# A change to a kernel

A Trainium2 kernel in raw Bass. Each change is traced through the code before it is run; then its result is given, and at the end why.

## The inputs

From the reference program:

~~~python
D_MODEL = 1024
BATCH = 1
SEQ = 512
DEPTH = 2
DEC_BATCH = 8
DEC_SEQ = 1
PAST_LEN = 1024
PAGE_SIZE = 128
N_MIXERS = 2
N_SWA_LAYERS = (DEPTH + 1) // 2
N_SSM_LAYERS = DEPTH // 2
HEAD_DIM = 64
N_HEADS = D_MODEL // HEAD_DIM
N_KV_HEADS = 4
GQA_GROUP = N_HEADS // N_KV_HEADS
WINDOW = 128
ATTN_BLOCK = WINDOW
CACHE_WIN = min(WINDOW, PAST_LEN)
PROMPT_WIN = min(WINDOW, SEQ)
SSM_GROUP = 16
N_SSM_GROUPS = D_MODEL // SSM_GROUP
SSM_STATE = 64
D_FF = 2816
CONV_W = 3
RMS_EPS = 1e-6
DT_MIN = 1e-3
DT_MAX = 1e-1
kernel_name = "swa_sink_s5_convffn_hybrid_step"
F32 = jnp.float32
~~~

The reference program's inputs, by name, type and shape:

~~~text
x_prompt: float32 [1, 512, 1024]
x_sample: float32 [8, 1, 1024]
cache_k: float32 [1, 8, 128, 4, 64]
cache_v: float32 [1, 8, 128, 4, 64]
state_ssm_re: float32 [1, 8, 64, 64]
state_ssm_im: float32 [1, 8, 64, 64]
state_conv: float32 [2, 8, 2, 5632]
norm_mix: float32 [2, 1024]
norm_ffn: float32 [2, 1024]
w_qkv: float32 [1, 1024, 1536]
w_o: float32 [1, 1024, 1024]
q_norm: float32 [1, 64]
k_norm: float32 [1, 64]
sinks: float32 [1, 16]
ssm_a_re: float32 [1, 64, 64]
ssm_a_im: float32 [1, 64, 64]
ssm_log_dt: float32 [1, 64]
ssm_b_re: float32 [1, 64, 64, 16]
ssm_b_im: float32 [1, 64, 64, 16]
ssm_c_re: float32 [1, 64, 16, 64]
ssm_c_im: float32 [1, 64, 16, 64]
ssm_d: float32 [1, 1024]
w_glu: float32 [1, 1024, 2048]
w_up: float32 [2, 1024, 5632]
conv_w: float32 [2, 3, 5632]
conv_b: float32 [2, 5632]
w_down: float32 [2, 2816, 1024]
~~~

## The kernel

This version passes the check below. Parts that the changes do not touch are left out, as marked.

~~~python
import math
from contextlib import ExitStack
import concourse.bass as bass
from concourse import mybir
ALU = mybir.AluOpType
ACT = mybir.ActivationFunctionType
AX = mybir.AxisListType
F32 = mybir.dt.float32
F32R = mybir.dt.float32r
BF16 = mybir.dt.bfloat16
P = 128
D, SEQ, NS = 1024, 512, 8
TOK = SEQ + NS
HALF = TOK // 2
KT = D // P
FF, F2 = 2816, 5632
NPAIR = FF // P // 2
HEADS, HD, KVH = 16, 64, 4
QK = (HEADS + KVH) // 2
NB = SEQ // P
GROUPS, GC, ST = 64, 16, 64
CH = 8
NC = SEQ // CH
GP = GROUPS // 2
JQ = 4
NJ = GP // JQ
# ... lines 27 to 31 left out
STAGES = [("qkv", "wqkv", 0, 12, KT), ("wo", "wo", 0, 8, KT)]
# ... lines 33 to 43 left out
INFO = {s[0]: s for s in STAGES}
# ... lines 45 to 54 left out
def trunk_program(nc, i, o):
    with ExitStack() as ctx:
        sems = {}
        def sem(name):
            if name not in sems:
                sems[name] = ctx.enter_context(nc.semaphore(name))
            return sems[name]
        cur = [(nc.sbuf_base + 63) // 64 * 64]
        def place(name, cols, dt=F32, at=None):
            size = (cols * (2 if dt == BF16 else 4) + 31) // 32 * 32
            off = cur[0] if at is None else at
            if at is None:
                cur[0] += size
            t = nc.alloc_sbuf_tensor_at(name, [P, cols], dt, offset=off)
            return t, off
        x, _ = place("x", KT * TOK)
# ... lines 71 to 77 left out
        hx_lo, _ = place("hx_lo", KT * TOK, F32R)
        hid_hi, D0 = place("hid_hi", NPAIR * TOK, F32R)
        hid_lo, _ = place("hid_lo", NPAIR * TOK, F32R)
        op_hi, _ = place("op_hi", KT * TOK, F32R, at=D0)
        op_lo, _ = place("op_lo", KT * TOK, F32R, at=D0 + 4 * KT * TOK)
        D1 = cur[0]
        XW = NC + NS + 1
        UW = NC + 2 * NS
        YW = NC + NS
        cur[0] += 4 * (GROUPS * UW + 2 * GP * XW)
        qkvT, _ = place("qkvT", 12 * TOK, at=D1)
        vtok, _ = place("vtok", NB * 256, at=D1 + 48 * TOK)
        vc, _ = place("vc", NS * 256, at=D1 + 48 * TOK + 4096)
        kc, _ = place("kc", NS * 256, at=D0 + 8 * KT * TOK)
        new_rows, _ = place("new_rows", 512, at=D0 + 8 * KT * TOK + 8192)
# ... lines 93 to 96 left out
        mask, _ = place("mask", 256, at=D1 + 37248)
        ksT, _ = place("ksT", NS * 2 * P, at=D0 + 25088)
        heads_out, _ = place("heads_out", SEQ, at=TMP)
        recips, _ = place("recips", SEQ, at=TMP + 2048)
        s_st, _ = place("s_st", P, at=TMP + 4096)
        s_pr, _ = place("s_pr", P, at=TMP + 4608)
        s_pT, _ = place("s_pT", P, at=TMP + 5120)
        qn_sq, _ = place("qn_sq", P, at=TMP + 5632)
        q_pair, _ = place("q_pair", P, at=TMP + 4608)
        q_st, _ = place("q_st", 65, at=D1 + 38272)
        q_rs, _ = place("q_rs", 66, at=D1 + 38560)
# ... lines 108 to 111 left out
        silu_g, _ = place("silu_g", TOK, at=D1 + 8448)
        hid, _ = place("hid", TOK, at=D1 + 10560)
        toep, _ = place("toep", CH * GROUPS * GC, at=D0)
        recs = [place(f"recs{b}", JQ * 2 * P, at=D0 + 32768 + 4096 * b)[0] for b in range(2)]
        ROTS = 5
        rots = [[place(f"rot{b}_{r}", JQ * NC, at=D0 + 40960 + 2048 * b + 1024 * r if b < 2 else w_end[2 * b - 4 + r])[0]
                 for r in range(2)] for b in range(ROTS)]
        wst, _ = place("wst", GP * 2 * P, at=HX)
        yc = [place(f"yc{b}", CH * P, at=HX + 4 * CH * P * b)[0] for b in range(2)]
        u_in, _ = place("u_in", GROUPS * UW, at=D1)
        xst, _ = place("xst", GP * 2 * XW, at=D1 + 4 * GROUPS * UW)
        hg, _ = place("hg", KT * TOK, at=D1 + 4 * GROUPS * UW)
        z_hi, _ = place("z_hi", KT * TOK, F32R, at=D1)
        z_lo, _ = place("z_lo", KT * TOK, F32R, at=D1 + 4 * GROUPS * UW)
        glu_in = [place(f"glu_in{b}", TOK, at=D0 + 2112 * b)[0] for b in range(2)]
        glu_out, _ = place("glu_out", TOK, at=D0 + 4224)
        ones, _ = place("ones", P)
        head_mean, _ = place("head_mean", P)
        sinks_of, _ = place("sinks_of", 8 * 2 * NB)
        nq_rms, _ = place("nq_rms", 8 * 2 * NB)
        kq_gain, _ = place("kq_gain", 1)
        ident, _ = place("ident", P)
        ident16, _ = place("ident16", P, BF16)
        masks, _ = place("masks", 1024, BF16)
        gains, _ = place("gains", 4 * KT)
        qk_gain, _ = place("qk_gain", 2)
        dskip, _ = place("dskip", GROUPS)
        step_sel, _ = place("step_sel", CH)
        rstd_u, _ = place("rstd_u", UW)
        sink, _ = place("sink", HEADS)
        nsink, _ = place("nsink", HEADS)
        sink_row, _ = place("sink_row", 1)
        nsink_row, _ = place("nsink_row", 1)
        eps, _ = place("eps", 1)
        soft, _ = place("soft", 6 * 12)
        s_soft, _ = place("s_soft", 8)
        sq = [place(f"sq{b}", TOK)[0] for b in range(2)]
        sqs, SQS = place("sqs", TOK)
        kp.append(place("kp1", TOK, at=SQS)[0])
        rstd, _ = place("rstd", TOK)
        cw, _ = place("cw", 44 * 3)
        cb, _ = place("cb", 44)
        cbuf, _ = place("cbuf", 2 * 44 * NS)
        pre, _ = place("pre", 44 * NS)
        crow, _ = place("crow", 44 * 10)
        h0, _ = place("h0", 2 * GP * NS)
        ah0, _ = place("ah0", 2 * GP * NS)
        x_fin, _ = place("x_fin", 2 * GP)
        mag8, _ = place("mag8", GP)
        rec, REC = place("rec", JQ * 2 * P)
        ptmp, _ = place("ptmp", 2 * JQ * 64)
        bb, BB = place("bb", 2 * GP * GC)
        cc, CC = place("cc", 2 * GP * GC)
        NL = 9
        pw, PW = place("pw", NL * 2 * 2 * GP)
        ccd = [place(f"ccd{h}", 4 * JQ * 2 * 2 * GC, at=(BB, PW)[h])[0] for h in range(2)]
        recd = [rec, place("rec1", JQ * 2 * P, at=D1 + 12672 + 16384)[0]]
        e_all, _ = place("e_all", 2 * GP * NC, at=D1 + 12672)
        rsb = [sq[1], sqs]
        skip_d = [place(f"skip_d{h}", GROUPS * GC // 2, at=(REC, CC + 2048)[h])[0] for h in range(2)]
        vrot = [place(f"vrot{b}", JQ * NC, at=REC + 1024 * b)[0] for b in range(2)]
        vtmp = [place(f"vtmp{b}", JQ * NC, at=REC + 2048 + 1024 * b)[0] for b in range(2)]
# ... lines 174 to 180 stand in the diff
        btmp, _ = place("btmp", 2 * GP * GC, at=D0 + 4096)
        assert cur[0] <= nc.sbuf_usable_end, (cur[0], nc.sbuf_usable_end)
        ps = ctx.enter_context(nc.psum_tensor("ps", [P, 8, 512], F32))
        def scratch(name, shape):
            return nc.dram_tensor(name, shape, F32).ap()
        g_scr = scratch("g_scr", (NJ, P, JQ * 2 * P))
        c_scr = scratch("c_scr", (NJ, P, JQ * 2 * P))
        e_scr = scratch("e_scr", (NJ, P, 2 * JQ * NC))
        h_scr = scratch("h_scr", (D, TOK))
        def tiles(t, k, n=1, w=TOK):
            return t[:, bass.ds(k * w, n * w)]
        def halves(ap):
            return ap.rearrange("p (h n) -> p h n", h=2)
        def acc(u):
            return ps[:, 2 * u:2 * u + 2, 0:HALF]
# ... lines 196 to 201 stand in the diff
        hi_done, lo_done = sem("w_hi_done"), sem("w_lo_done")
        units_done, evac = sem("units_done"), sem("evac")
        sq_done, sqs_done = sem("sq_done"), sem("sqs_done")
        hx_hi_done, hx_ready = sem("hx_hi_done"), sem("hx_ready")
        stat_done, sd_done, rstd_done = sem("stat_done"), sem("sd_done"), sem("rstd_done")
        op_ready, hid_ready = sem("op_ready"), sem("hid_ready")
# ... lines 208 to 214 left out
        def loop(eng, n, first, body):
            for k in range(first):
                body(k)
            with eng.Fori(first, n) as k:
                body(k)
        def ccd_view(j):
            n = JQ * 2 * 2 * GC
            return ccd[j // 4][:, (j % 4) * n:(j % 4 + 1) * n].rearrange("p (q r e c) -> p q r e c", q=JQ, r=2, e=2)
        h3 = h_scr.rearrange("(g c) t -> c g t", c=GC)
        def gather(eng, k, s):
            dst = u_in[GC * s:GC * (s + 1), :].rearrange("p (g c) -> p g c", g=GROUPS)
# ... lines 226 to 232 stand in the diff
            return low[:, 4 * e:4 * e + 4], s[:, 4 * e:4 * e + 4]
        def pair_soft(j):
            s = soft[:, 24 * (j % 3):24 * (j % 3) + 24]
# ... lines 236 to 246 left out
        def by_step(ap):
            return ap.rearrange("p (c s) -> p s c", s=CH)
        turned = ps[:, 6:8, 0:4 * YW].rearrange("p b (s n) -> p b s n", n=YW)[:, :, :, NS:YW]
        block = ctx.enter_context(nc.Block())
        @block.sync
        def _(sp):
            def load_tile(stage, n, b):
                name, w, row, _, kt = INFO[stage]
                u = BASE[stage] + 2 * n + b
                sp.wait_ge(lo_done, u + 1)
                if stage == "qkv":
# ... lines 258 to 321 left out
            for b in range(2):
                sp.wait_ge(sem(f"g_out{b}"), 16 * NJ // 2)
# ... lines 324 to 326 left out
            for k in range(KT):
                sp.wait_ge(sem("h_done"), k + 1)
                sp.dma_start(h_scr[k * P:(k + 1) * P, :], tiles(hg, k)).then_inc(sem(f"h_out{k % 2}"), 16)
# ... lines 330 to 339 left out
            def load_recs(j):
                if j >= 2:
                    sp.wait_ge(sem("y_mm"), j - 1)
                sp.dma_start(recs[j % 2][:], c_scr[j]).then_inc(sem(f"c_in{j % 2}"), 16)
            u_tile(KT - 1)
            sp.wait_ge(units_done, BASE["glu"] + 2)
            load_unit("glu", 1)
            for b in range(2):
                sp.wait_ge(sem(f"c_out{b}"), 16 * NJ // 2)
# ... lines 349 to 352 left out
            for h in range(2):
                sp.wait_ge(sem("rsb_full"), h + 1)
# ... lines 355 to 369 left out
            sp.wait_ge(sem("x_fin_done"), NJ)
            sp.wait_ge(sem("v_used"), NJ)
# ... lines 372 to 386 left out
        def _(pool):
# ... lines 388 to 399 left out
            for n, name in enumerate(("b_re", "b_im")):
                pool.dma_start(braw[:, n * GP * GC:(n + 1) * GP * GC], i[name]).then_inc(prm_in, 16)
            for n, name in enumerate(("c_re", "c_im")):
                pool.dma_start(cc[:, n * GP * GC:(n + 1) * GP * GC], i[name]).then_inc(prm_in, 16)
# ... lines 404 to 458 left out
            def query_rstd(r, lo, hi):
# ... lines 460 to 471 left out
                pool.tensor_scalar(nq_rms[:, lo:n], q_rs[:, lo:n], -SCALE, None, ALU.mult).then_inc(sem("q_rstd"), 1)
# ... lines 473 to 491 left out
            pool.wait_ge(op_ready, 8)
# ... lines 493 to 514 left out
            for j in range(NJ):
                if j >= 2:
                    pool.wait_ge(sem(f"c_out{j % 2}"), 16 * (j // 2))
                else:
                    pool.wait_ge(sem(f"g_out{j}"), 16 * NJ // 2)
# ... lines 520 to 532 left out
            for b in range(2):
                pool.wait_ge(sem(f"c_out{b}"), 16 * NJ // 2)
# ... lines 535 to 551 left out
            pool.memset(sel_w[:, 112:112 + GC], 1.0 / D).then_inc(sem("sel_made"), 1)
# ... lines 553 to 556 left out
            pool.memset(u3[:, :, NS + NC:UW], 0.0).then_inc(sem("u_zeroed"), 1)
            def u_tile(k):
# ... lines 559 to 562 left out
                pool.dma_start(u3[0:GC, g, 0:NS], h3[:, g, SEQ:TOK]).then_inc(sem("u_in_late"), 16)
                pool.dma_start(u3[P - GC:P, g, NS + NC:UW], h3[:, g, SEQ:TOK]).then_inc(sem("u_in_late"), 16)
            for k in range(KT - 1):
                u_tile(k)
            pool.wait_ge(units_done, BASE["glu"] + 2)
            for h in range(2):
                pool.memset(toep[:, h * CH * 512:(h + 1) * CH * 512], 0.0).then_inc(sem("toep_zeroed"), 1)
# ... lines 570 to 576 left out
            pool.wait_ge(sem("u_in_late"), 16 * (CH + 2 - SPG) * KT)
# ... lines 578 to 587 left out
            for j in range(NJ):
# ... lines 589 to 600 left out
                tt(out[:, :, 1, :], t0, t1, ALU.add).then_inc(sem("x_done"), 1)
# ... lines 602 to 607 left out
        def _(act):
# ... lines 609 to 612 left out
            def norm_in(n, k, b, slots=2):
                if not (n == 0 and isinstance(k, int) and k < 2):
                    act.wait_ge(sqs_done, n * KT + k + 1 - slots)
                if n != 2:
                    act.activation(sq[b][:], tiles(x, k), ACT.Square).then_inc(sq_done, 1)
                if n in HX_NORM:
                    act.activation(tiles(hx_hi, k), tiles(x, k), ACT.Copy,
                                   scale=gains[:, bass.ds(n * KT + k, 1)]).then_inc(hx_hi_done, 1)
                if n == 2:
# ... lines 622 to 627 left out
                    act.activation(sq[b][:], tiles(x, k), ACT.Square).then_inc(sq_done, 1)
            def norm_sd(n):
# ... lines 630 to 632 left out
                else:
                    act.activation(halves(sq[0][:]), stat_at(n), ACT.Sqrt, bias=eps[:]).then_inc(sd_done, 1)
            def stage(name, work, last_k=None):
                n = INFO[name][3] // 2
                kt = INFO[name][4]
                nxt = ORDER.index(name) + 1
                k_next = STAGES[nxt][4] if nxt < len(STAGES) else None
                def body(it, k):
                    for b in range(2):
                        u = BASE[name] + 2 * it + b
                        waits_norm = name in NORM_OF and isinstance(it, int) and it == 0 and b == 0
                        if waits_norm and name == "qkv":
                            norm_sd(0)
                        if k and name != "dn01":
                            split(u + 2, b, k)
                        if waits_norm and name != "qkv":
                            norm_sd(NORM_OF[name])
                        work(it, b, u)
                        if k and name == "dn01":
                            split(u + 2, b, k)
                first = n - 1 if name in ("qkv", "dn01") else 1 if name[:2] == "up" else 0
                for it in range(first):
                    body(it, kt)
                if first < n - 1:
                    with act.Fori(first, n - 1) as it:
                        body(it, kt)
                body(n - 1, k_next)
# ... lines 660 to 764 left out
            def ffn(layer, half):
                tb = 44 * layer
                hb = (2 * layer + half) * NPAIR
                def hid_hi_of(it):
                    act.wait_ge(hid_prod, hb + it + 1)
                    act.activation(tiles(hid_hi, it), hid[:], ACT.Copy).then_inc(hid_hi_done, 1)
                def up(it, b, u):
# ... lines 772 to 777 left out
                    act.activation(conv[b][:], up_row[b][:, 2:UCOL], ACT.Identity,
                                   scale=cw[:, bass.ds(t * 3 + 2, 1)],
                                   bias=cb[:, bass.ds(t, 1)]).then_inc(conv_first, 1)
# ... lines 781 to 792 left out
                stage(f"up{layer}{half}", up)
                hid_hi_of(NPAIR - 1)
                stage(f"dn{layer}{half}", residual(2) if (layer, half) == (0, 1) else (lambda it, b, u: None))
            stage("wo", residual(1))
            ffn(0, 0)
            ffn(0, 1)
            def weights_out(j):
                act.wait_ge(sem("g_turned"), j + 1)
                n = 1 if j < BOTH else 2
                act.activation(wst[:, j * 1024:j * 1024 + n * 512].rearrange("p (b n) -> p b n", b=n),
                               ps[:, turn_bank(j):turn_bank(j) + n, :], ACT.Copy).then_inc(sem("wst_act"), 1)
            def responses_out(h):
                act.wait_ge(sem("resp_done"), 4 * h + 4)
                if h == 1:
                    act.wait_ge(sem("resp_turned"), 1)
                act.activation(resp_t, ps[:, 6, :], ACT.Copy).then_inc(sem("resp_out"), 1)
# ... lines 809 to 815 stand in the diff
                               mag8[:, JQ * j:JQ * (j + 1)].rearrange("p (q o) -> p q o", o=1).to_broadcast(
                                   [P, JQ, NC - 1]), ACT.Copy).then_inc(sem("decay_made"), 1)
            for j in range(NJ):
                weights_out(j)
                if j == 1:
                    norm_sd(2)
                if j == 3:
# ... lines 823 to 835 stand in the diff
                    break
                if j + 2 < NJ:
                    decays(j + 2)
# ... lines 839 to 841 left out
                for e in range(2):
                    ins = act.activation(
                        yc[j % 2][0:YW, :].rearrange("n (t q f c) -> n q t f c", t=CH, q=JQ, f=2)[:, :, :, e, :],
                        ps[0:YW, 4 + e, :].rearrange("n (q t c) -> n q t c", q=JQ, t=CH),
                        ACT.Gelu_apprx_tanh)
                ins.then_inc(sem("yc_done"), 1)
            def glu(it, b, u):
                if b == 1:
# ... lines 850 to 852 left out
                    act.wait_ge(sem("glu_done"), it + 1)
                    norm_in(3, it, 0, slots=1)
            stage("glu", glu)
# ... lines 856 to 858 left out
        def _(dve):
# ... lines 860 to 869 left out
            def norm_in(n, k, b, first=False):
                dve.wait_ge(sq_done, n * KT + k + 1)
                if first:
                    dve.tensor_copy(sqs[:], sq[b][:]).then_inc(sqs_done, 1)
                else:
                    dve.wait_ge(sqs_done, n * KT + k)
                    dve.tensor_tensor(sqs[:], sqs[:], sq[b][:], ALU.add).then_inc(sqs_done, 1)
# ... lines 877 to 881 left out
            def norm_rstd(n):
                dve.wait_ge(sd_done, n + 1)
                dve.reciprocal(rstd[:], sq[0][:]).then_inc(rstd_done, 1)
                dve.wait_ge(rstd_done, n + 1)
            def stage(name, take, work=None):
                n = INFO[name][3] // 2
                kt = INFO[name][4]
                nxt = ORDER.index(name) + 1
                k_next = STAGES[nxt][4] if nxt < len(STAGES) else None
                def body(it, k):
                    for b in range(2):
                        u = BASE[name] + 2 * it + b
                        waits_norm = name in NORM_OF and isinstance(it, int) and it == 0 and b == 0
                        if waits_norm:
                            if name != "qkv":
                                split(u + 2, b, k)
                            norm_rstd(NORM_OF[name])
                        if take:
                            take(it, b, u)
                        if k and (not waits_norm or name == "qkv") and name != "dn01":
                            split(u + 2, b, k)
                        if work:
                            work(it, b, u)
                        if k and name == "dn01":
                            split(u + 2, b, k)
                first = n - 1 if name == "qkv" else 1 if name[:2] == "up" or name in PREPARES else 0
                for it in range(first):
                    body(it, kt)
                if first < n - 1:
                    with dve.Fori(first, n - 1) as it:
                        body(it, kt)
                body(n - 1, k_next)
# ... lines 914 to 928 left out
            tt, ts, stt = dve.tensor_tensor, dve.tensor_scalar, dve.scalar_tensor_tensor
# ... lines 930 to 996 left out
            def key_norm(k):
# ... lines 998 to 1001 left out
                stt(raw, raw, qk_gain[:, 1:2], k_rms[k][:], ALU.mult, ALU.mult).then_inc(sem("qk_normed"), 1)
# ... lines 1003 to 1012 left out
            def masked(j, half):
# ... lines 1014 to 1016 left out
                for e in range(2):
                    a = 2 * j + e
                    for blk in (2 * half, 2 * half + 1):
                        lo, c0 = lowest(blk), (blk % 2) * 256
# ... lines 1021 to 1029 left out
                else:
                    after(ins)
                    low, _, r = pair_soft(j)
                    tt(r, low, sinks_of[:, 8 * j:8 * j + 8], ALU.add).then_inc(sem("maxed"), 1)
# ... lines 1034 to 1083 left out
            def attn_out(j, part):
                o = heads_out[:]
                if part == 0:
                    dve.wait_ge(sem("pv_done"), j + 1)
                    dve.wait_ge(sem("r_out"), j + 1)
                    if j:
                        dve.wait_ge(op_ready, j)
                    tt(o, ps[:, 6, :], recips[:], ALU.mult).then_inc(sem("o_done"), 1)
                    dve.wait_ge(sem("o_done"), j + 1)
                    dve.tensor_copy(tiles(op_hi, j)[:, 0:SEQ], o).then_inc(sem("o_hi"), 1)
                else:
                    dve.wait_ge(sem("o_hi"), j + 1)
                    tt(tiles(op_lo, j)[:, 0:SEQ], o, tiles(op_hi, j)[:, 0:SEQ].bitcast(F32),
                       ALU.subtract).then_inc(op_ready, 1)
# ... lines 1098 to 1113 left out
            def sample_out():
                dve.wait_ge(sem("pT_even"), 5)
                sc = s_st[:].rearrange("p (n k e g) -> p e k g n", n=NS, k=2, e=2)
                hi, lo = [t[:].rearrange("p (k g t) -> p k g t", k=2, g=4)[:, :, :, SEQ:TOK] for t in (op_hi, op_lo)]
# ... lines 1118 to 1146 left out
            def residual(name, n=None):
                def take(it, b, u):
                    m = 2 * it + b
                    dve.wait_ge(units_done, u + 3)
                    tt(halves(tiles(x, m)), acc(b), halves(tiles(x, m)), ALU.add).then_inc(evac, 1)
# ... lines 1152 to 1156 left out
            def ffn(layer, half):
# ... lines 1158 to 1170 left out
                def take(it, b, u):
# ... lines 1172 to 1176 left out
                    tt(halves(up_row[b][:, 2:UCOL]), acc(b), halves(rstd[:]), ALU.mult).then_inc(evac, 1)
                def work(it, b, u):
# ... lines 1179 to 1183 left out
                    stt(c[:, 0:SEQ], up_row[b][:, 0:SEQ], cw[:, bass.ds(t * 3, 1)], c[:, 0:SEQ],
                        ALU.mult, ALU.add).then_inc(conv_part, 1)
                    tt(c[:, SEQ:TOK], c[:, SEQ:TOK], pre[:, bass.ds(t * NS, NS)], ALU.add)
                    dve.wait_ge(conv_part, n + 1)
                    stt(c[:, 0:SEQ], up_row[b][:, 1:1 + SEQ], cw[:, bass.ds(t * 3 + 1, 1)], c[:, 0:SEQ],
                        ALU.mult, ALU.add).then_inc(conv_done, 1)
# ... lines 1190 to 1200 left out
                if (layer, half) == (0, 1):
                    dve.wait_ge(late_in, 32)
                    dve.wait_ge(sem("ccd_done"), NJ)
                    for h in range(2):
                        g = slice(h * GROUPS // 2, (h + 1) * GROUPS // 2)
                        after(tt(skip_d[h][:].rearrange("p (g c) -> p g c", c=GC),
                                 dskip[:, g].rearrange("p (g o) -> p g o", o=1).to_broadcast([P, GROUPS // 2, GC]),
                                 ident[:, P - GC:P].rearrange("p (o c) -> p o c", o=1).to_broadcast(
                                     [P, GROUPS // 2, GC]), ALU.mult))
                residual(f"dn{layer}{half}", 2 if (layer, half) == (0, 1) else None)
            residual("wo", 1)
            ffn(0, 0)
            ffn(0, 1)
            u3 = u_in[:].rearrange("p (g c) -> p g c", g=GROUPS)
            def scale_u(k):
                v = u3[:, CH * k:CH * (k + 1), :]
                tt(v, v, rstd_u[:].rearrange("p (o c) -> p o c", o=1).to_broadcast([P, CH, UW]),
                   ALU.mult).then_inc(sem("u_ready"), 1)
            def weights_out(j):
                dve.wait_ge(sem("g_turned"), j + 1)
                dve.tensor_copy(wst[:, j * 1024 + 512:(j + 1) * 1024],
                                ps[:, turn_bank(j) + 1, :]).then_inc(sem("wst_dve"), 1)
            def responses_out(h):
                dve.wait_ge(sem("resp_turned"), h + 1)
                if h == 1:
                    dve.wait_ge(stat_done, 3)
                tt(rsb[h][:, 0:512], ps[:, 7, :], skip_d[h][:], ALU.add).then_inc(sem("rsb_full"), 1)
            for j in range(BOTH):
                weights_out(j)
                if j == 2:
                    dve.wait_ge(sd_done, 3)
# ... lines 1232 to 1238 stand in the diff
                    dve.wait_ge(sem("u_in_late"), 16 * (CH + 2 - SPG) * KT)
                    scale_u(0)
                if j == 4:
                    responses_out(0)
            scale_u(1)
            def z_part(j):
# ... lines 1245 to 1251 stand in the diff
                   z_hi[:, c0 + SEQ:c0 + TOK].bitcast(F32), ALU.subtract).then_inc(op_ready, 1)
# ... lines 1253 to 1259 stand in the diff
                dve.wait_ge(sem("v_done"), j + 1)
                dve.wait_ge(sem(f"e_in{j % ROTS}"), 32 * (j // ROTS + 1))
                tt(vt[0], v[0][:, :, 0:NC], e[0], ALU.mult)
                after(tt(vt[1], v[1][:, :, 0:NC], e[1], ALU.mult))
                after(tt(vr[0], vt[0], vt[1], ALU.add))
# ... lines 1265 to 1274 stand in the diff
                    dve.wait_ge(sem("x_done"), j - 1)
                dve.wait_ge(sem("decay_made"), j + 1)
                for ri in range(2):
                    ins = dve.tensor_tensor_scan(zst[b][:, ri * JQ * NC:(ri + 1) * JQ * NC], decay[b],
                                                 vrot[ri][:], 0.0, ALU.mult, ALU.add)
                ins.then_inc(sem("z_done"), 1)
# ... lines 1281 to 1291 stand in the diff
                dve.wait_ge(units_done, u + 3)
                if b == 0:
                    dve.tensor_copy(halves(glu_in[0][:]), acc(0)).then_inc(evac, 1)
                    dve.wait_ge(evac, u + 3)
                else:
# ... lines 1297 to 1303 stand in the diff
            ffn(1, 0)
            ffn(1, 1)
        @block.tensor
        def _(pe):
            def unit(stage, n, b, hi, lo, kwait=None):
                unit_part(stage, n, b, hi, lo, 0, INFO[stage][4], kwait)
            def unit_part(stage, n, b, hi, lo, k0, k1, kwait=None):
                kt = INFO[stage][4]
                u = BASE[stage] + 2 * n + b
                if k0 == 0:
                    pe.wait_ge(lo_done, u + 3)
                    pe.wait_ge(evac, u + 1)
                for k in range(k0, k1):
                    if kwait:
                        pe.wait_ge(kwait[0], kwait[1] + k + 1)
                    wh, wl = w_hi[b][:, k * P:(k + 1) * P], w_lo[b][:, k * P:(k + 1) * P]
                    for h in range(2):
                        c0 = k * TOK + h * HALF
                        xh, xl = hi[:, c0:c0 + HALF], lo[:, c0:c0 + HALF]
                        out = ps[:, 2 * b + h, 0:HALF]
                        pe.matmul(out, wh, xh, start=(k == 0), stop=False)
                        pe.matmul(out, wh, xl, start=False, stop=False)
                        ins = pe.matmul(out, wl, xh, start=False, stop=(k == kt - 1))
                if k1 == kt:
                    ins.then_inc(units_done, 1)
            def step_stat():
                pe.wait_ge(sqs_done, KT * 3)
                pe.wait_ge(sem("sel_made"), 1)
                for c0 in (0, NS + NC):
                    pe.matmul(ps[:, 0, c0:c0 + NS], ones[:], sqs[:, SEQ:TOK], start=True, stop=True)
                for t in range(CH):
                    at = (CH - 1 - t) * GC
                    ins = pe.matmul(ps[:, 0, NS:NS + NC], sel_w[:, at:at + P], by_step(sqs[:, 0:SEQ])[:, t],
                                    start=(t == 0), stop=(t == CH - 1))
                ins.then_inc(stat_done, 1)
            def norm_stat(n):
                pe.wait_ge(sqs_done, KT * (n + 1))
                for h in range(2):
# ... lines 1342 to 1358 stand in the diff
                if k == 0:
                    pe.wait_ge(sem("mean_set"), 1)
                else:
                    pe.wait_ge(sd_done, 1)
                for h in range(2):
                    ins = pe.matmul(misc[1 - k][:, h], head_mean[:], sq[k][:, h * HALF:(h + 1) * HALF],
                                    start=True, stop=True)
                ins.then_inc(sem("qk_stat"), 1)
            def query_stat(t):
# ... lines 1368 to 1374 left out
                s, bank = sq[t % 2], 7 - t // 6
                for blk in range(NB):
                    c0 = (t if t < 6 else t - 6) * 8 + 2 * blk
                    ins = pe.matmul(ps[:, bank, c0:c0 + 2], s[:, blk * P:(blk + 1) * P],
                              head_mean[:].rearrange("p (e c) -> p e c", e=2)[:, :, 0], start=True, stop=True)
                ins.then_inc(sem("qk_stat"), 1)
            def scores(j, half):
# ... lines 1382 to 1395 left out
                for blk in (2 * half, 2 * half + 1):
                    k0 = max(blk - 1, 0)
# ... lines 1398 to 1408 left out
            def values_turn():
# ... lines 1410 to 1412 left out
                for blk in range(NB):
                    for v in range(2):
                        c0 = (blk % 2) * 256 + v * P
# ... lines 1416 to 1422 left out
            def keys_turn(r):
# ... lines 1424 to 1428 left out
                for m in range(8):
                    c0 = (8 * r + m) * P
                    ins = pe.transpose(ps[:, 4 + m // 4, (m % 4) * P:(m % 4) * P + P], kc[:, c0:c0 + P], ident[:])
                ins.then_inc(sem("ks_turned"), 1)
            def sample_scores(p):
# ... lines 1434 to 1436 left out
                for n in range(NS):
                    c0 = n * HEADS + 8 * p
# ... lines 1439 to 1466 left out
            def sample_values():
# ... lines 1468 to 1470 left out
                for n in range(NS):
                    for p in range(2):
                        c0 = n * HEADS + 8 * p
                        pe.matmul(ps[:, 5, 384 + c0:384 + c0 + 8], vc[:, n * 256 + p * P:n * 256 + (p + 1) * P],
                                  s_pT[:, c0:c0 + 8], start=True, stop=True)
            def turn(a):
# ... lines 1477 to 1496 left out
                for blk in range(NB):
                    for prev in ((0,) if blk == 0 else (1, 0)):
                        slot = 2 * blk - prev
                        c0 = blk * 256 + (0 if prev else P)
# ... lines 1501 to 1536 left out
            for j in range(NPR):
# ... lines 1538 to 1545 left out
                if j == NPR - 2:
                    pe.wait_ge(sem("s_ready"), 1)
                    unit_part("wo", 0, 0, op_hi, op_lo, 0, 3, (op_ready, 0))
# ... lines 1549 to 1556 stand in the diff
            stage("dn01", hid_hi, hid_lo, (hid_ready, NPAIR))
            def tables(j):
                return wst[:, j * 1024:(j + 1) * 1024].rearrange("p (q r n) -> p q r n", q=JQ, r=2)
            def turn_tables(j):
                g4 = tables(j)
                if j == 1:
                    pe.wait_ge(evac, BASE["glu"] + 2)
                if j >= 2:
                    pe.wait_ge(sem("wst_act"), j - 1)
                    pe.wait_ge(sem("wst_dve"), min(j - 1, BOTH))
                for q in range(JQ):
                    for ri in range(2):
                        m = 2 * q + ri
                        ins = pe.transpose(ps[:, turn_bank(j) + m // 4, (m % 4) * P:(m % 4) * P + P],
                                           g4[:, q, ri, :], ident[:])
                ins.then_inc(sem("g_turned"), 1)
            def responses(j):
                g4 = tables(j)
                if j == 0:
                    pe.wait_ge(sem("g_in"), 16 * NJ)
# ... lines 1577 to 1579 left out
                for ri in range(2):
                    for q in range(JQ):
                        ins = pe.matmul(ps[32 * q:32 * q + 32, 6, (j % 4) * P:(j % 4) * P + P],
                                        ccd_view(j)[:, q, ri].rearrange("p e c -> p (e c)"), g4[:, q, ri, :],
                                        start=(ri == 0), stop=(ri == 1), skip_group_check=True)
                ins.then_inc(sem("resp_done"), 1)
            def turn_responses(h):
                pe.wait_ge(sem("resp_out"), h + 1)
                if h == 1:
                    pe.wait_ge(sem("rsb_full"), 1)
                for m in range(4):
                    ins = pe.transpose(ps[:, 7, m * P:(m + 1) * P], resp_t[:, m * P:(m + 1) * P], ident[:])
                ins.then_inc(sem("resp_turned"), 1)
            def states_in(j):
                if j in (3, 4):
# ... lines 1595 to 1630 stand in the diff
                    pe.wait_ge(sem("x_seeded"), 1)
                for q in range(JQ):
                    for ri in range(2):
                        c0 = ((JQ * j + q) * 2 + ri) * XW
                        for e in range(2):
                            r = slice(64 * e, 64 * e + 64)
                            ins = pe.matmul(y_out(q, e), xst[r, c0:c0 + YW], c5[r, q, ri, :], start=False,
                                            stop=(ri == 1), skip_group_check=True)
                ins.then_inc(sem("y_mm"), 1)
            def turn_outputs(j):
                pe.wait_ge(sem("yc_done"), j + 1)
                if j >= 1:
                    pe.wait_ge(op_ready, 8 + j)
                for t in range(CH):
                    ins = pe.transpose(ps[:, 6 + t // 4, (t % 4) * YW:(t % 4 + 1) * YW],
                                       yc[j % 2][0:YW, t * P:(t + 1) * P], ident[0:YW, 0:YW])
                ins.then_inc(sem("z_turned"), 1)
            for j in range(NJ):
                responses(j)
                turn_tables(j)
                if j == 1:
# ... lines 1652 to 1669 stand in the diff
            stage("dn11", hid_hi, hid_lo, (hid_ready, 3 * NPAIR))
def kernel(**inputs):
    import numpy as np
# ... lines 1673 to 1678 left out
    d["xT"] = np.concatenate([a["x_prompt"].reshape(SEQ, D), a["x_sample"].reshape(NS, D)]).T
# ... lines 1680 to 1683 left out
    d["wo"] = a["w_o"][0].reshape(2, 2, 4, HD, KT, P).transpose(4, 1, 3, 0, 2, 5).reshape(KT, P, KT * P)
# ... lines 1685 to 1722 left out
    arrays, ins, res = {}, {}, {}
# ... lines 1724 to 1726 left out
        ins[name] = nc.dram_tensor(f"in_{name}", v.shape, _mybir.dt.from_np(v.dtype), kind="ExternalInput").ap()
# ... lines 1728 to 1743 left out
~~~

## The check

Each version is built for the chip and then run in the instruction-level simulator with its race detector on. The run must end, and the outputs must be finite and agree with the reference within bounds. A version can fail by a data race, a semaphore race, a deadlock, NaN or inf, wrong values, a read of memory that it has not written, or a refusal by the build. The simulator fills memory that was never written with NaN and refuses most reads of bytes that still belong to an earlier tile.

## Change 1, to the kernel above

~~~diff
--- before.py
+++ after.py
@@ -174,7 +174,7 @@
         sel_w = ptmp[:, 0:240]
         rstd2 = sq[0][:, 0:UW]
         resp_t = rstd[:, 0:512]
-        decay = [sq[0][:, 0:JQ * NC], rstd[:, 0:JQ * NC]]
+        decay = [sq[0][:, b * JQ * NC:(b + 1) * JQ * NC] for b in range(2)]
         zst = [place(f"zst{b}", 2 * JQ * NC, at=CC + 2048 * b)[0] for b in range(2)]
         prm, _ = place("prm", 16 * GP, at=D0 + 8192)
         braw, _ = place("braw", 2 * GP * GC, at=D0)
@@ -196,6 +196,8 @@
         misc = [ps[:, 4:6, 0:HALF], ps[:, 6:8, 0:HALF]]
         def stat_at(n):
             return misc[0]
+        def v_bank(j):
+            return 2 if j and j % 2 == 0 else 0
         def turn_bank(j):
             return 2 if j % 2 else 4
         w_in = [sem("w_in0"), sem("w_in1")]
@@ -226,7 +228,7 @@
             return eng.dma_start(dst[:, CH * k:CH * (k + 1), NS:NS + NC],
                                  h3[:, CH * k:CH * (k + 1), s * NC:(s + 1) * NC])
         SPG = 5
-        BOTH = 6
+        BOTH = 5
         def soft_of(a):
             e = a % 2
             low, s, _ = pair_soft(a // 2)
@@ -809,7 +811,7 @@
             def decays(j):
                 b = j % 2
                 if j < 2:
-                    act.wait_ge(sem("decay_zeroed"), b + 1)
+                    act.wait_ge(sem("decay_zeroed"), 1)
                 else:
                     act.wait_ge(sem("z_done"), j - 1)
                 act.activation(decay[b].rearrange("p (q c) -> p q c", q=JQ)[:, :, 1:NC],
@@ -823,13 +825,13 @@
                     responses_out(0)
                 if j == BOTH - 1:
                     decays(0)
+                    decays(1)
             responses_out(1)
-            decays(1)
             for j in range(NJ + 1):
                 if j >= 1:
                     c0 = (j - 1) * TOK
                     act.wait_ge(sem("z_turned"), j)
-                    act.activation(z_hi[:, c0:c0 + SEQ].rearrange("p (c b s) -> p b s c", b=2, s=CH // 2),
+                    act.activation(z_hi[:, c0:c0 + SEQ].rearrange("p (b s c) -> p b s c", b=2, s=CH // 2),
                                    turned, ACT.Copy)
                     act.activation(z_hi[:, c0 + SEQ:c0 + TOK], ps[:, 6, 0:NS], ACT.Copy).then_inc(sem("z_hi"), 1)
                 if j == NJ:
@@ -1232,7 +1234,7 @@
                     dve.reciprocal(rstd_u[:], rstd2).then_inc(rstd_done, 1)
                     dve.wait_ge(rstd_done, 3)
                     dve.sem_inc(sem("rstd_u_done"), 1)
-                    dve.memset(decay[0].rearrange("p (q c) -> p q c", q=JQ)[:, :, 0:1], 0.0
+                    dve.memset(sq[0][:, 0:2 * JQ * NC].rearrange("p (q c) -> p q c", q=2 * JQ)[:, :, 0:1], 0.0
                                ).then_inc(sem("decay_zeroed"), 1)
                 if j == 3:
                     dve.wait_ge(sem("u_in"), 16 * SPG * KT)
@@ -1245,7 +1247,7 @@
                 dve.wait_ge(sem("z_hi"), j + 1)
                 dve.wait_ge(sem("x_fin_done"), j + 1)
                 c0 = j * TOK
-                in_steps = "p (c b s) -> p b s c"
+                in_steps = "p (b s c) -> p b s c"
                 tt(z_lo[:, c0:c0 + SEQ].rearrange(in_steps, b=2, s=CH // 2), turned,
                    z_hi[:, c0:c0 + SEQ].bitcast(F32).rearrange(in_steps, b=2, s=CH // 2), ALU.subtract)
                 tt(z_lo[:, c0 + SEQ:c0 + TOK], ps[:, 6, 0:NS],
@@ -1253,7 +1255,7 @@
             a4 = ah0[:].rearrange("p (r q n) -> p r q n", r=2, q=GP)
             for j in range(NJ):
                 b = j % 2
-                v = [ps[:, 2 * b + ri, 0:288].rearrange("p (q c) -> p q c", q=JQ) for ri in range(2)]
+                v = [ps[:, v_bank(j) + ri, 0:288].rearrange("p (q c) -> p q c", q=JQ) for ri in range(2)]
                 e = [t[:].rearrange("p (q c) -> p q c", q=JQ) for t in rots[j % ROTS]]
                 vr = [t[:].rearrange("p (q c) -> p q c", q=JQ) for t in vrot]
                 vt = [t[:].rearrange("p (q c) -> p q c", q=JQ) for t in vtmp]
@@ -1265,10 +1267,9 @@
                 tt(vt[0], v[1][:, :, 0:NC], e[0], ALU.mult)
                 after(tt(vt[1], v[0][:, :, 0:NC], e[1], ALU.mult))
                 after(tt(vr[1], vt[0], vt[1], ALU.subtract))
-                for ri in range(2):
-                    ins = tt(a4[:, ri, JQ * j:JQ * (j + 1), :], v[ri][:, :, NC:NC + NS],
-                             a4[:, ri, JQ * j:JQ * (j + 1), :], ALU.add)
-                ins.then_inc(sem("v_used"), 1)
+                v8 = ps[:, v_bank(j):v_bank(j) + 2, 0:288].rearrange("p r (q c) -> p r q c", q=JQ)[:, :, :, NC:NC + NS]
+                aj = a4[:, :, JQ * j:JQ * (j + 1), :]
+                tt(aj, v8, aj, ALU.add).then_inc(sem("v_used"), 1)
                 if j >= 3:
                     z_part(j - 3)
                 if j >= 2:
@@ -1281,11 +1282,10 @@
                 dve.wait_ge(sem("z_done"), j + 1)
                 if j == 0:
                     scale_u(2)
-                    responses_out(1)
-                    dve.memset(decay[1].rearrange("p (q c) -> p q c", q=JQ)[:, :, 0:1], 0.0
-                               ).then_inc(sem("decay_zeroed"), 1)
                 elif j < 4:
                     scale_u(j + 4)
+                if j == 1:
+                    responses_out(1)
             for j in range(NJ - 3, NJ):
                 z_part(j)
             def glu(it, b, u):
@@ -1297,7 +1297,9 @@
                     dve.wait_ge(sem("tanh_done"), it + 1)
                     stt(glu_out[:], glu_in[1][:], 1.0, glu_in[0][:], ALU.add, ALU.mult).then_inc(evac, 1)
                     dve.wait_ge(evac, u + 3)
-                    stt(tiles(x, it), glu_out[:], 0.5, tiles(x, it), ALU.mult, ALU.add).then_inc(sem("glu_done"), 1)
+                    xs, xd = by_step(x[:, bass.ds(it * TOK, SEQ)]), x[:, bass.ds(it * TOK + SEQ, NS)]
+                    stt(xs, glu_out[:, 0:SEQ].rearrange("p (s c) -> p s c", s=CH), 0.5, xs, ALU.mult, ALU.add)
+                    stt(xd, glu_out[:, SEQ:TOK], 0.5, xd, ALU.mult, ALU.add).then_inc(sem("glu_done"), 1)
                     dve.wait_ge(sem("glu_done"), it + 1)
                     norm_in(3, it, 0, isinstance(it, int) and it == 0)
             stage("glu", None, glu)
@@ -1342,17 +1344,24 @@
                     ins = pe.matmul(stat_at(n)[:, h], ones[:], sqs[:, h * HALF:(h + 1) * HALF],
                                     start=True, stop=True)
                 ins.then_inc(stat_done, 1)
-            def stage(name, hi, lo, ready, first_done=False):
-                if not first_done:
-                    unit(name, 0, 0, hi, lo, ready)
+            def rest(name, hi, lo):
+                with pe.Fori(1, INFO[name][3] // 2) as n:
+                    for b in range(2):
+                        unit(name, n, b, hi, lo)
+            def two_units(name, hi, lo, k0, ready, lead):
+                unit_part(name, 0, 0, hi, lo, k0, KT - 1, ready)
+                unit_part(name, 0, 1, hi, lo, 0, lead, ready)
+                unit_part(name, 0, 0, hi, lo, KT - 1, KT, ready)
+                unit_part(name, 0, 1, hi, lo, lead, KT, ready)
+                rest(name, hi, lo)
+            def stage(name, hi, lo, ready):
+                unit(name, 0, 0, hi, lo, ready)
                 if name == "qkv":
                     pe.wait_ge(ones_in, 16)
                 if name in NORM_OF:
                     norm_stat(NORM_OF[name])
                 unit(name, 0, 1, hi, lo)
-                with pe.Fori(1, INFO[name][3] // 2) as n:
-                    for b in range(2):
-                        unit(name, n, b, hi, lo)
+                rest(name, hi, lo)
             pe.sem_inc(units_done, 2)
             def key_stat(k):
                 pe.wait_ge(sem("qk_sq"), k + 1)
@@ -1549,8 +1558,7 @@
                 elif j == NPR - 1:
                     unit_part("wo", 0, 0, op_hi, op_lo, 3, 6, (op_ready, 0))
                 pv(j)
-            unit_part("wo", 0, 0, op_hi, op_lo, 6, KT, (op_ready, 0))
-            stage("wo", op_hi, op_lo, None, first_done=True)
+            two_units("wo", op_hi, op_lo, 6, (op_ready, 0), 3)
             stage("up00", hx_hi, hx_lo, (hx_ready, KT))
             stage("dn00", hid_hi, hid_lo, (hid_ready, 0))
             stage("up01", hx_hi, hx_lo, None)
@@ -1595,36 +1603,38 @@
                     pe.wait_ge(sem("u_ready_late"), j - 2)
                 else:
                     pe.wait_ge(sem("u_ready"), j + 1 if j < 3 else j - 1)
-                pe.wait_ge(sem("wst_act"), 1 if j == 0 else NJ)
-                pe.wait_ge(sem("wst_dve"), 1 if j == 0 else BOTH)
-                if j >= 2:
-                    pe.wait_ge(sem("v_used"), j - 1)
+                pe.wait_ge(sem("wst_act"), NJ if j == 2 else j + 1)
+                pe.wait_ge(sem("wst_dve"), min(j + 1, BOTH))
+                if j >= 1:
+                    pe.wait_ge(sem("v_used"), 1 if j == 1 else j - 1)
                 for q in range(JQ):
                     gp = JQ * j + q
                     for ri in range(2):
                         for e in range(2):
                             g = 2 * gp + e
                             c0 = (gp * 2 + ri) * P + 64 * e
-                            ins = pe.matmul(ps[64 * e:64 * e + 64, 2 * (j % 2) + ri, q * 72:(q + 1) * 72],
+                            ins = pe.matmul(ps[64 * e:64 * e + 64, v_bank(j) + ri, q * 72:(q + 1) * 72],
                                             wst[:, c0:c0 + 64], u_in[:, g * UW + NS:(g + 1) * UW],
                                             start=True, stop=True)
                 ins.then_inc(sem("v_done"), 1)
-            def outputs(j):
+            def y_out(q, e):
+                return ps[0:YW, 4 + e, q * P:(q + 1) * P]
+            def table_outputs(j):
                 if j == 0:
+                    pe.wait_ge(sem("wst_act"), NJ - 1)
                     pe.wait_ge(sem("toep_in0"), 16 * CH)
                 if j == NJ // 2:
                     pe.wait_ge(sem("toep_in1"), 16 * CH)
                 if j >= 1:
                     pe.wait_ge(sem("yc_done"), j)
-                c5 = recs[j % 2][:].rearrange("p (q r n) -> p q r n", q=JQ, r=2)
                 t3 = toep[:].rearrange("p (h t g c) -> p h t g c", h=2, t=CH, c=GC)
-                def y_out(q, e):
-                    return ps[0:YW, 4 + e, q * P:(q + 1) * P]
                 for q in range(JQ):
                     for e in range(2):
                         g = 2 * (JQ * j + q) + e
                         pe.matmul(y_out(q, e), u_in[:, g * UW:g * UW + YW], t3[:, g // 32, :, g % 32, :],
                                   start=(q == 0), stop=False, skip_group_check=True)
+            def state_outputs(j):
+                c5 = recs[j % 2][:].rearrange("p (q r n) -> p q r n", q=JQ, r=2)
                 pe.wait_ge(sem(f"c_in{j % 2}"), 16 * (j // 2 + 1))
                 pe.wait_ge(sem("x_done"), j + 1)
                 if j == 0:
@@ -1652,18 +1662,28 @@
                     step_stat()
                 if j == 4:
                     turn_responses(0)
-                if j == BOTH - 1:
                     states_in(0)
-            states_in(1)
+                if j == 6:
+                    states_in(1)
+            table_outputs(0)
             turn_responses(1)
-            for j in range(NJ + 3):
-                if 2 <= j < NJ:
+            states_in(2)
+            state_outputs(0)
+            for j in range(3, NJ + 3):
+                if j < NJ:
                     states_in(j)
-                if j >= 3:
-                    turn_outputs(j - 3)
-                if 2 <= j < NJ + 2:
-                    outputs(j - 2)
-            stage("glu", z_hi, z_lo, (op_ready, 8))
+                if j == NJ:
+                    pe.wait_ge(sem("v_used"), NJ)
+                    unit_part("glu", 0, 0, z_hi, z_lo, 0, 2, (op_ready, 8))
+                elif j == NJ + 1:
+                    unit_part("glu", 0, 0, z_hi, z_lo, 2, 4, (op_ready, 8))
+                elif j == NJ + 2:
+                    unit_part("glu", 0, 0, z_hi, z_lo, 4, 6, (op_ready, 8))
+                turn_outputs(j - 3)
+                if j < NJ + 2:
+                    table_outputs(j - 2)
+                    state_outputs(j - 2)
+            two_units("glu", z_hi, z_lo, 6, (op_ready, 8), 4)
             stage("up10", hx_hi, hx_lo, (hx_ready, 2 * KT))
             stage("dn10", hid_hi, hid_lo, (hid_ready, 2 * NPAIR))
             stage("up11", hx_hi, hx_lo, None)
~~~

### Trace

1. The diff's hunks, in order.
- `decay` moves from sq[0] plus rstd to two 256-column halves of sq[0].
- `v_bank` gives banks 0-1 for j=0 and odd j, and banks 2-3 for j=2,4,6.
- `BOTH` goes from 6 to 5.
- ACT: both decays wait for `decay_zeroed` 1, and `decays(1)` moves to j=4. The z_hi view becomes `(b s c)`.
- DVE: one memset zeroes both decay heads; z_lo takes the new view; v reads use `v_bank`; the two ah0 adds become one; `responses_out(1)` moves from the end of j=0 to the end of j=1. The glu residual is written through `by_step`.
- PE: `rest`/`two_units` are split out of `stage`, for wo and glu. `states_in` waits change; `outputs` is split into table and state parts; `states_in(0)`, `(1)`, `(2)` move; early glu parts are issued at j=8,9,10.

2. Decay buffers. sq[0] has 520 columns and the halves need 512. rstd2 is columns 0:80 of it; `dve.wait_ge(rstd_done, 3)` precedes the memset, so its reader is finished. The memset view is 8 groups of 64, column 0 of each, covering both halves. `decays(2)` waits for z_done 1 and `decays(3)` for z_done 2, each the last scan of that half. resp_t now has rstd without a decay in it.

3. BOTH=5. DVE copies tables 0..4, and ACT takes n=2 from j=5. `turn_tables(5)` waits for wst_dve 4 and `turn_tables(6)` for 5. Tables 5..7 belong to ACT alone. Consistent.

4. v banks.
- j=0 writes banks 0-1; the stat in bank 0 was read before sd_done 3, rstd_u and u_ready 1, which states_in(0) awaits.
- j=1 reuses them after v_used 1.
- j=2 uses banks 2-3, last used by tables 5 and 7: wst_act 8 covers ACT. DVE's read of table 3 in bank 3 needs wst_dve 4, while this wait is only 3; however, PE already passed wst_dve 4 at `turn_tables(5)`.
- j=3 waits for v_used 2 (user j=1), j=4 for 3 (user j=2), j=7 for 6 (user j=5). All hold.

5. `table_outputs(0)` starts banks 4-5, last filled by table 6. The wait wst_act 7 covers it, and DVE's table 4 was covered by wst_dve 5 at `turn_tables(6)`. Does toep_in0 need later PE work? Its input needs rsb_full 1, from `turn_responses(0)` at j=4, already issued. No cycle is visible.

6. The merged add: out and in1 are ah0 in SBUF, in0 is `v8` in PSUM with free dims [512,2],[72,4],[1,8]. One PSUM input, three free dims, shape [P,2,4,8] on all sides. Legal.

7. z order. Column is now step*64 + chunk, from `turned` [p,b,s,n] without reordering. glu is column-wise, and `by_step` gives x as [P,8,64], matched by glu_out `(s c)` with s=8. The eight sample columns are handled separately. Values agree. Only the second stt increments glu_done; the Trainium skill describes the VectorE queue as strict FIFO, and that puts the first one ahead.

8. Early glu parts. At j=8, v_used 8 is awaited, so banks 0-3 are free of v. k=0,1 need op_ready 10, while turn_outputs(4) at j=7 already waited for 12. k=2,3 need 12 and k=4,5 need 14, reached by z_part(5), which depends on turn_outputs(5) issued at j=8. In `two_units`, unit 1 accumulates in banks 2-3, unit 0 in 0-1, so the start flags do not meet. units_done still counts unit 0 first. For wo, unit 1 begins after op_ready 7 instead of 8; the attention's use of banks 2-3 is in left-out lines.

9. The moved `responses_out(1)`. It reads bank 7: `tt(rsb[h][:, 0:512], ps[:, 7, :], skip_d[h][:], ALU.add)`, then increments rsb_full to 2. Who writes bank 7 next? `turn_outputs(0)`, at PE j=3, transposes t=4..7 into bank 7 (`6 + t // 4`). Its only wait is yc_done 1, since op_ready applies from j=1. Does anything order it after the DVE read?

10. Before the change: responses_out(1) sat at the end of DVE j=0, ahead of j=1's v_used increment; PE's states_in(3) waited for v_used 2, so that wait closed bank 7. After it: DVE j=1 performs the add with `then_inc(sem("v_used"), 1)`, reaching 2, then the scans, z_done 2, scale_u(5), and only then responses_out(1). So v_used 2 no longer implies that bank 7 was read.

11. The other waits from `turn_responses(1)` to `turn_outputs(0)`:
- states_in(2): u_ready 3 (scale_u(2), DVE j=0), wst_act 8, wst_dve 3, v_used 1.
- state_outputs(0): c_in0 16, x_done 1, x_seeded 1. x_done 1 is the pool's j=0, driven by z_done 1.
- states_in(3): u_ready_late 1, wst_act 4, wst_dve 4, v_used 2.
- turn_outputs(0): yc_done 1, ACT's j=0 Gelu after y_mm 1; ACT's decays(2) waits for z_done 1 only.

None carries DVE's end of j=1. rsb_full 2 is awaited on the sync queue. The load of recs 0 appears to belong right after the c_out waits, before the rsb_full loop, though those lines and the x_seeded producer are left out.

12. Could the two meet? After v_used 2, PE issues 16 short matmuls and then the transposes; DVE still has two scans, scale_u and a 512-column read. If pool and ACT have delivered yc_done 1, the transposes land in bank 7 unread or being read. In-order queues help neither side, since these are different engines. The skill warns that a TensorE write and a VectorE read of one bank and quadrant at once raise a collision error, and asks for a semaphore guard by bank. Bank 6 is safe: resp_out 2 precedes turn_responses(1).

13. Deadlock check for the move: responses_out(1) needs resp_turned 2, from turn_responses(1), which needs resp_out 2, rsb_full 1 and toep_in0; PE reaches it with states_in(1) needing u_ready 2, wst_act 2, wst_dve 2 and v_used 1. No cycle, given e_in1, whose issue is left out.

14. Weighing: arithmetic, shapes, decay halves and v banks hold. The one open fault is bank 7: DVE's response read against PE's first output transpose, with the former v_used 2 ordering lost. The forecast is a data race there; the remaining doubt is an ordering hidden behind c_in0 or x_seeded.

Verdict before the run: it fails with a data race (chance of passing: 27 in 100).

### Result

The version read memory that it had not written, or went out of bounds.

~~~text
RuntimeError: Attempt to read data for sbuf tensor skip_d1_167 (id: 124) accessed memory that's potentially conflicting with
  - zst1_173 (line 68, 
~~~

## Trying a fix

The message, cut after "line 68", says that a read of `skip_d1_167` meets bytes now belonging to `zst1_173`. Both tensors start at CC + 2048: `skip_d[1]` has 64 * 16 / 2 = 512 columns and `zst[1]` has 2 * 4 * 64 = 512, so both fill the same 2048 bytes. The j=1 scans write `zst[b]` with b = 1. The change's lines `if j == 1: responses_out(1)` stand after them, so the addition reads overwritten skip terms. The repair must read `skip_d[1]` before the j=1 scans. It must also precede `v_used` 2, which closes bank 7 against `turn_outputs(0)`, the gap of steps 9 to 12. The end of j=0 gives both; a place between the `v_used` increment and the scans would cure only the overlap. The printed `skip_d[0]` and `vrot` overlap is safe: `responses_out(0)` precedes the loop, and in the loop the wait of an `after` stands before the first write of `vrot`.

~~~diff
--- before.py
+++ after.py
@@ -1283,8 +1283,7 @@
                 if j == 0:
                     scale_u(2)
+                    responses_out(1)
                 elif j < 4:
                     scale_u(j + 4)
-                if j == 1:
-                    responses_out(1)
             for j in range(NJ - 3, NJ):
                 z_part(j)
~~~

The skip terms are read before `zst[1]` is first written, and `v_used` 2 again follows the bank 7 read, so `states_in(3)` orders the output transposes after it. The earlier wait for `resp_turned` 2 closes no cycle: before `turn_responses(1)` the tensor engine needs `v_used` 1, `u_ready` 2 and `toep_in0`, none later than this point. What remains is a fault hidden further on, in the early glu parts or in left-out lines. Chance of passing: 84 in 100.

The patched version passed the check.

The run confirms the patched order in the simulator; the version was not run on a chip. The patch cures the overlap and gives up the later place of `responses_out(1)`. No run tested the bank 7 order alone. "It must also precede `v_used` 2" is too strong: a wait for `rsb_full` 2 in `turn_outputs(0)` would also close bank 7. "Must read `skip_d[1]` before the j=1 scans" holds only while both tensors share an address.

## Why change 1 failed

DVE fills `skip_d[1]` once, in its `ffn(0, 1)` just before the dn01 residual, so nothing restores it after the scans. Before the change, `responses_out(1)` ran at the end of j=0, whose scans write only `zst[0]`, at CC to CC + 2048. The rule on stale bytes is the check's; by the code's addresses a chip would add scan state to the responses and get wrong values (not run).

The trace in hindsight. Steps 9 to 12 looked at one operand only. Step 9 quoted `tt(rsb[h][:, 0:512], ps[:, 7, :], skip_d[h][:], ALU.add)` and asked only who writes bank 7 next. Step 10 even listed "then the scans" before `responses_out(1)`, without asking what the scans overwrite. Step 2 examined the decay buffers, but no step examined `zst` against the `place` calls.

The bank 7 suspicion was a separate matter. The lost ordering through `v_used` 2 follows from the code, and the patched version restores it, because `responses_out(1)` again precedes the j=1 increment. Whether it was a race stays open: the lines that place the load of `recs[0]` are left out, and a load issued after the sync queue's wait for `rsb_full` 2 would order bank 7 through `c_in0`. No run shows that race: the simulator stopped on the `skip_d1` read. The "one open fault" of step 14 was false: it missed the overlap, which the vector engine's own program order brings about on every schedule. The verdict was right that the version fails, but named another kind of failure.

To carry over. When a read is moved past other instructions on its engine, work out the byte range of every operand it reads. Check those bytes against each write that it now follows, and against each write on any engine that is no longer ordered after it, in SBUF as well as in the PSUM bank, with tensors placed on the same bytes by `at=` included; in PSUM, check the bank and quadrant also against each read or write of another engine that is no longer ordered with it.
